# A change to a kernel

A Trainium2 kernel in Tile for eight cores. Each change is traced through the code before it is run; then its result is given, and at the end why.

## The inputs

From the reference program:

~~~python
D_MODEL = 1024
BATCH = 1
SEQ = 1024
DEPTH = 1
CONV_CH = D_MODEL // 2
CONV_WIDTH = 31
DA_HEADS = 4
DA_HEAD_DIM = 64
DA_V_DIM = 2 * DA_HEAD_DIM
ATTN_W = DA_HEADS * DA_V_DIM
N_BRANCH = 2
COL_CONV = 2 * CONV_CH
COL_Q = DA_HEADS * 2 * DA_HEAD_DIM
COL_K = DA_HEADS * 2 * DA_HEAD_DIM
COL_V = ATTN_W
COL_GATE = N_BRANCH * D_MODEL
IN_COLS = COL_CONV + COL_Q + COL_K + COL_V + COL_GATE
N_GROUPS = 4
EXPERTS_PER_GROUP = 8
N_EXPERTS = N_GROUPS * EXPERTS_PER_GROUP
TOP_K_IN_GROUP = 2
D_EXPERT = D_MODEL // 2
Q_BLOCK = 128
ROW_BLOCK = 128
EPS = 1e-6
kernel_name = "hybrid_conv_diffattn_hmoe_block"
_drawn_inputs = setup_float32
def setup_float32(seed: int = 0) -> dict:
    key = jax.random.key(0)
    ks = jax.random.split(key, 26)
    f32 = jnp.float32
    def nrm(k, shape, scale):
        return jax.random.normal(k, shape, f32) * scale
    L, D, C = DEPTH, D_MODEL, CONV_CH
    return {
        "x": nrm(ks[0], (BATCH, SEQ, D), 1.0),
        "attn_norm_g": 1.0 + nrm(ks[1], (L, D), 0.05),
        "w_in": nrm(ks[2], (L, D, IN_COLS), D ** -0.5),
        "conv_dw_w": nrm(ks[3], (L, CONV_WIDTH, C), CONV_WIDTH ** -0.5),
        "conv_dw_b": nrm(ks[4], (L, C), 0.02),
        "conv_ln_g": 1.0 + nrm(ks[5], (L, C), 0.05),
        "conv_ln_b": nrm(ks[6], (L, C), 0.02),
        "w_conv_out": nrm(ks[7], (L, C, D), C ** -0.5),
        "q_norm_g": 1.0 + nrm(ks[8], (L, DA_HEAD_DIM), 0.05),
        "k_norm_g": 1.0 + nrm(ks[9], (L, DA_HEAD_DIM), 0.05),
        "lambda_q1": nrm(ks[10], (L, DA_HEAD_DIM), 0.1),
        "lambda_k1": nrm(ks[11], (L, DA_HEAD_DIM), 0.1),
        "lambda_q2": nrm(ks[12], (L, DA_HEAD_DIM), 0.1),
        "lambda_k2": nrm(ks[13], (L, DA_HEAD_DIM), 0.1),
        "subln_g": 1.0 + nrm(ks[14], (L, DA_V_DIM), 0.05),
        "w_attn_out": nrm(ks[15], (L, ATTN_W, D), ATTN_W ** -0.5),
        "w_out": nrm(ks[16], (L, D, D), D ** -0.5),
        "ffn_norm_g": 1.0 + nrm(ks[17], (L, D), 0.05),
        "w_router_group": nrm(ks[18], (L, D, N_GROUPS), D ** -0.5),
        "b_router_group": nrm(ks[19], (L, N_GROUPS), 0.01),
        "w_router_expert": nrm(ks[20], (L, D, N_EXPERTS), D ** -0.5),
        "b_router_expert": nrm(ks[21], (L, N_EXPERTS), 0.01),
        "w_gate_e": nrm(ks[22], (L, N_EXPERTS, D, D_EXPERT), D ** -0.5),
        "w_up_e": nrm(ks[23], (L, N_EXPERTS, D, D_EXPERT), D ** -0.5),
        "w_down_e": nrm(ks[24], (L, N_EXPERTS, D_EXPERT, D), D_EXPERT ** -0.5),
    }
def setup_float32(seed=0):
    import zlib
    import numpy as np
    out = dict(_drawn_inputs(seed))
    spreads = {}
    factors = {'conv_ln_b': 3.378, 'lambda_q1': 4.68, 'b_router_group': 5.086, 'b_router_expert': 4.785}
    for name, (base, spread) in spreads.items():
        noise = np.random.default_rng([zlib.crc32(name.encode()), seed]).standard_normal(out[name].shape)
        drawn = base * np.exp(spread * noise) if base else spread * noise
        out[name] = __import__('jax').numpy.asarray(drawn.astype(out[name].dtype))
    for name, factor in factors.items():
        out[name] = (out[name] * factor).astype(out[name].dtype)
    return out
def setup_inputs():
    return {k: jnp.asarray(v).astype(jnp.bfloat16) for k, v in setup_float32(0).items()}
~~~

## The kernel

This version passes the check below.

~~~python
import concourse.bass as bass
from concourse import mybir
from concourse.kernels.custom_comms.mesh import (
    tile_mesh_allgather_device,
    tile_mesh_alltoall_device,
    tile_mesh_einops_device,
)
from concourse.masks import make_identity
BF = mybir.dt.bfloat16
F32 = mybir.dt.float32
I32 = mybir.dt.int32
U32 = mybir.dt.uint32
A = mybir.ActivationFunctionType
OP = mybir.AluOpType
AX = mybir.AxisListType
G8 = [list(range(8))]
EPS = 1e-6
NB = 8
def input_shard_spec():
    e = ("core_a", "core_b", "hbm")
    return {
        "w_gate_e": (None, e, None, None),
        "w_up_e": (None, e, None, None),
        "w_down_e": (None, e, None, None),
        "conv_dw_w": (None, None, e),
        "conv_dw_b": (None, e),
    }
def kernel(tc, ins, outs):
    nc = tc.nc
    pid = nc.sync.partition_id()
    V, S, PE, PL = nc.vector, nc.scalar, nc.tensor, nc.gpsimd
    with (
        tc.sbuf_pool(name="const", bufs=1) as cp,
        tc.sbuf_pool(name="big", bufs=1) as bp,
        tc.sbuf_pool(name="wts", bufs=1) as wp,
        tc.sbuf_pool(name="work", bufs=2) as wk,
        tc.psum_pool(name="ps", bufs=1) as pp,
        tc.tile_pool(name="dram", bufs=1, space=bass.MemoryType.DRAM) as dp,
    ):
        def bank(shape, tag, bufs, dt=F32):
            return pp.tile(shape, dt, name="ps_" + tag, tag=tag, bufs=bufs)
        w_in = ins["w_in"][0]
        xin = ins["x"][0]
        x = bp.tile([128, NB, 1024], BF, name="x", offset=0)
        wall = bp.tile([128, 8, 384], BF, name="wall", offset=32768)
        wgt = bp.tile([128, 8, 256], BF, name="wgt", offset=38912)
        def wcol(off, n):
            return w_in[:, bass.ds(off, n)].rearrange("(k p) f -> p k f", p=128)
        def ldx(b):
            nc.sync.dma_start(out=x[:, b, :], in_=xin[b * 128:(b + 1) * 128, :])
        rows = cp.tile([32, 128], BF, name="rows")
        V.memset(rows[:], 0.0)
        S.dma_start(out=rows[0:8, :], in_=ins["attn_norm_g"][0].rearrange("(k p) -> k p", p=128))
        ldx(0)
        ldx(1)
        nc.sync.dma_start(out=wall[:, :, 0:64], in_=wcol(1024 + pid * 64, 64))
        nc.sync.dma_start(out=wall[:, :, 64:128], in_=wcol(1536 + pid * 64, 64))
        nc.sync.dma_start(out=wall[:, :, 192:320], in_=wcol(2048 + (pid // 2) * 128, 128))
        nc.sync.dma_start(out=wall[:, :, 128:192], in_=wcol(pid * 64, 64))
        nc.sync.dma_start(out=wall[:, :, 320:384], in_=wcol(512 + pid * 64, 64))
        for b in range(2, 8):
            ldx(b)
        bc = cp.tile([128, 6, 64], BF, name="bc")
        for i, n in enumerate(["q_norm_g", "k_norm_g"]):
            S.dma_start(out=bc[:, i, :], in_=ins[n][0].partition_broadcast(128))
        cw = cp.tile([32, 128], BF, name="cw")
        V.memset(cw[:], 0.0)
        S.dma_start(out=cw[0:31, 0:64], in_=ins["conv_dw_w"][0])
        S.dma_start(out=cw[1:31, 64:128], in_=ins["conv_dw_w"][0, 0:30, :])
        dwb = cp.tile([1, 64], BF, name="dwb")
        S.dma_start(out=dwb[:], in_=ins["conv_dw_b"][:, :])
        PL.dma_start(out=rows[8:16, :], in_=ins["ffn_norm_g"][0].rearrange("(k p) -> k p", p=128))
        PL.dma_start(out=rows[16:20, :], in_=ins["conv_ln_g"][0].rearrange("(k p) -> k p", p=128))
        PL.dma_start(out=rows[20:24, :], in_=ins["conv_ln_b"][0].rearrange("(k p) -> k p", p=128))
        PL.dma_start(out=rows[24:25, :], in_=ins["subln_g"][:, :])
        for i, n in enumerate(["lambda_q1", "lambda_k1", "lambda_q2", "lambda_k2"]):
            PL.dma_start(out=bc[:, 2 + i, :], in_=ins[n][0].partition_broadcast(128))
        br = cp.tile([128, 36], BF, name="br")
        PL.dma_start(out=br[:, 0:4], in_=ins["b_router_group"][0].partition_broadcast(128))
        PL.dma_start(out=br[:, 4:36], in_=ins["b_router_expert"][0].partition_broadcast(128))
        nc.sync.dma_start(out=wgt[:], in_=wcol(2560 + pid * 256, 256))
        xo = wp.tile([128, 1024], BF, name="xo")
        nc.sync.dma_start(out=xo[:], in_=xin[bass.ds(pid * 128, 128), :])
        wco = bp.tile([128, 4, 1024], BF, name="wco", offset=98304)
        nc.sync.dma_start(out=wco[:], in_=ins["w_conv_out"][0].rearrange("(k p) f -> p k f", p=128))
        wao = bp.tile([128, 4, 1024], BF, name="wao", offset=106496)
        nc.sync.dma_start(out=wao[:], in_=ins["w_attn_out"][0].rearrange("(k p) f -> p k f", p=128))
        wout = bp.tile([128, 8, 1024], BF, name="wout", offset=114688)
        nc.sync.dma_start(out=wout[:], in_=ins["w_out"][0].rearrange("(k p) f -> p k f", p=128))
        wr = wp.tile([128, 8, 36], BF, name="wr")
        nc.sync.dma_start(out=wr[:, :, 0:4], in_=ins["w_router_group"][0].rearrange("(k p) f -> p k f", p=128))
        nc.sync.dma_start(out=wr[:, :, 4:36], in_=ins["w_router_expert"][0].rearrange("(k p) f -> p k f", p=128))
        GO = {0: (48, 56, 64), 1: (72, 80, 88), 2: (40, 32, 24), 3: (0, 8, 16)}
        weg, weu, wed = [], [], []
        ident = cp.tile([128, 128], BF, name="ident")
        make_identity(nc, ident[:])
        ones = cp.tile([128, 128], BF, name="ones")
        V.memset(ones[:], 1.0)
        tri = cp.tile([128, 128], BF, name="tri")
        PL.affine_select(out=tri[:], in_=ones[:], pattern=[[1, 128]], compare_op=OP.is_ge,
                         fill=0.0, base=0, channel_multiplier=-1)
        stri = cp.tile([128, 128], BF, name="stri")
        PL.affine_select(out=stri[:], in_=ones[:], pattern=[[1, 128]], compare_op=OP.is_ge,
                         fill=0.0, base=-1, channel_multiplier=-1)
        negh = cp.tile([128, 16], F32, name="negh")
        V.memset(negh[:], -0.5)
        iota1 = cp.tile([128, 128], F32, name="iota1")
        PL.iota(iota1[:], [[1, 128]], base=1, channel_multiplier=0, allow_small_or_imprecise_dtypes=True)
        iota1b = cp.tile([128, 128], BF, name="iota1b")
        V.tensor_copy(iota1b[:], iota1[:])
        pcol = cp.tile([128, 1], F32, name="pcol")
        PL.iota(pcol[:], [[0, 1]], base=0, channel_multiplier=1, allow_small_or_imprecise_dtypes=True)
        def rsq(out, ssq, n, scale):
            t = wk.tile([128, n], F32, name="rsq_t", tag=f"rsq{n}")
            PL.tensor_scalar(out=t[:], in0=ssq, scalar1=scale, scalar2=EPS, op0=OP.mult, op1=OP.add)
            PL.tensor_tensor(out=out, in0=t[:], in1=negh[:, 0:n], op=OP.pow)
        gat = cp.tile([128, 8], F32, name="gat")
        pt = bank([128, 8], "t", 2, BF)
        PE.transpose(pt[:], rows[0:8, :], ident[0:8, 0:8])
        V.tensor_copy(gat[:], pt[:])
        def fold(w, c0, c1):
            for k in range(8):
                V.tensor_scalar_mul(w[:, k, c0:c1], w[:, k, c0:c1], gat[:, k:k + 1])
        fold(wall, 0, 384)
        def late_consts():
            pt = bank([128, 32], "t", 2, BF)
            PE.transpose(pt[:], rows[:], ident[0:32, 0:32])
            V.tensor_copy(gcol[:], pt[:])
            V.tensor_scalar_mul(gcolh[:], gcol[:], 0.5)
            V.tensor_scalar_mul(subg[:], gcol[:, 24:25], 0.8)
            V.tensor_tensor(out=lp[:], in0=bc[:, 2:6:2, :], in1=bc[:, 3:6:2, :], op=OP.mult)
            V.tensor_reduce(out=ls[:], in_=lp[:], axis=AX.X, op=OP.add)
            S.activation(le[:], ls[:], A.Exp)
            V.tensor_tensor(out=nlam[:], in0=le[:, 1:2], in1=le[:, 0:1], op=OP.subtract)
            V.tensor_scalar_add(nlam[:], nlam[:], -0.2)
            fold(wgt, 0, 256)
        gcol = cp.tile([128, 32], F32, name="gcol")
        gcolh = cp.tile([128, 32], F32, name="gcolh")
        subg = cp.tile([128, 1], F32, name="subg")
        cwt = cp.tile([128, 32], F32, name="cwt")
        wd = cp.tile([128, 16, 64], BF, name="wd")
        id2 = cp.tile([128, 64], BF, name="id2")
        def conv_consts():
            pt2 = bank([128, 32], "t", 2, BF)
            PE.transpose(pt2[:], cw[:], ident[0:32, 0:32])
            V.tensor_copy(cwt[:], pt2[:])
            V.tensor_copy(id2[0:64, :], ident[0:64, 0:64])
            V.tensor_copy(id2[64:128, :], ident[64:128, 64:128])
            for i in range(16):
                j = 30 - 2 * i
                V.tensor_scalar(out=wd[:, i, :], in0=id2[:], scalar1=cwt[:, j:j + 1], scalar2=0.5,
                                op0=OP.mult, op1=OP.mult)
        gqk = cp.tile([128, 64], F32, name="gqk")
        V.scalar_tensor_tensor(out=gqk[:], in0=bc[:, 0, :], scalar=0.125, in1=bc[:, 1, :], op0=OP.mult, op1=OP.mult)
        gmax = cp.tile([128, 1], F32, name="gmax")
        V.tensor_reduce(out=gmax[:], in_=gqk[:], axis=AX.X, op=OP.max, apply_absolute_value=True)
        nbound = cp.tile([128, 1], F32, name="nbound")
        V.tensor_scalar_mul(nbound[:], gmax[:], -64.0)
        lp = cp.tile([128, 2, 64], F32, name="lp")
        ls = cp.tile([128, 2], F32, name="ls")
        le = cp.tile([128, 2], F32, name="le")
        nlam = cp.tile([128, 1], F32, name="nlam")
        hT = bp.tile([128, 8, 1024], BF, name="hT", offset=16384)
        qkT = wp.tile([64, NB, 2, 128], BF, name="qkT", tag="tqk")
        va = wp.tile([128, NB, 193], BF, name="va")
        V.memset(va[:, :, 192:193], 1.0)
        y2 = wp.tile([128, 33 + 1024], BF, name="y2")
        V.memset(y2[:, 0:33], 0.0)
        osend = bp.tile([128, NB, 128], F32, name="osend", offset=0)
        csend = wp.tile([128, NB, 64], BF, name="csend")
        gsend = bp.tile([128, NB, 256], BF, name="gsend", offset=43008)
        ssx = cp.tile([128, 8], F32, name="ssx")
        msx = cp.tile([128, 8], F32, name="msx")
        ems = cp.tile([128, 8], F32, name="ems")
        rx = cp.tile([128, 8], F32, name="rx")
        rxh = cp.tile([128, 8], F32, name="rxh")
        ssq = cp.tile([128, 16], F32, name="ssq")
        rqk = cp.tile([128, 16], F32, name="rqk")
        cps = bank([128, NB, 64], "c", 1)
        pj = {}
        prs = {}
        ths = {}
        def st_t(b):
            p = bank([128, 8, 128], "t", 2, BF)
            for k in range(8):
                PE.transpose(p[:, k, :], x[:, b, k * 128:(k + 1) * 128], ident[:])
            V.tensor_copy(hT[:, :, b * 128:(b + 1) * 128], p[:])
            junk = wk.tile([128, 1024], BF, name="junk", tag="ba")
            c = slice(b, b + 1)
            S.activation(junk[:], x[:, b, :], A.Square, accum_out=ssx[:, c])
            PL.tensor_scalar(out=msx[:, c], in0=ssx[:, c], scalar1=1.0 / 1024, scalar2=EPS, op0=OP.mult, op1=OP.add)
            PL.tensor_tensor(out=rx[:, c], in0=msx[:, c], in1=negh[:, 0:1], op=OP.pow)
            PL.tensor_scalar(out=rxh[:, c], in0=rx[:, c], scalar1=0.5, scalar2=None, op0=OP.mult)
            PL.tensor_scalar(out=ems[:, c], in0=msx[:, c], scalar1=EPS, scalar2=None, op0=OP.mult)
        def st_p(b):
            p = bank([128, 384], "m", 2)
            pj[b] = p
            for k in range(8):
                PE.matmul(p[:], hT[:, k, b * 128:(b + 1) * 128], wall[:, k, :], start=(k == 0), stop=(k == 7))
            sq = wk.tile([128, 128], BF, name="sq")
            for i in range(2):
                S.activation(sq[:, i * 64:(i + 1) * 64], p[:, i * 64:(i + 1) * 64], A.Square,
                             accum_out=ssq[:, 2 * b + i:2 * b + i + 1])
            c = slice(2 * b, 2 * b + 2)
            t = wk.tile([128, 2], F32, name="tqk")
            PL.tensor_scalar(out=t[:], in0=ssq[:, c], scalar1=1.0 / 64, scalar2=ems[:, b:b + 1], op0=OP.mult, op1=OP.add)
            PL.tensor_tensor(out=rqk[:, c], in0=t[:], in1=negh[:, 0:2], op=OP.pow)
            th = wk.tile([128, 64], BF, name="th")
            S.activation(th[:], p[:, 320:384], A.Tanh, scale=rxh[:, b:b + 1])
            S.mul(va[:, b, 0:192], p[:, 128:320], rx[:, b:b + 1])
            ths[b] = th
        def st_c(b):
            p = pj.pop(b)
            th = ths.pop(b)
            yy = wk.tile([128, 2, 64], BF, name="yy")
            V.scalar_tensor_tensor(out=yy[:], in0=th[:].unsqueeze(1).to_broadcast([128, 2, 64]), scalar=1.0,
                                   in1=va[:, b, 0:64].unsqueeze(1).to_broadcast([128, 2, 64]), op0=OP.add, op1=OP.mult)
            qk = wk.tile([128, 2, 64], BF, name="qk")
            V.scalar_tensor_tensor(out=qk[:, 0, :], in0=p[:, 0:64], scalar=rqk[:, 2 * b:2 * b + 1], in1=gqk[:],
                                   op0=OP.mult, op1=OP.mult)
            V.tensor_scalar_mul(qk[:, 1, :], p[:, 64:128], rqk[:, 2 * b + 1:2 * b + 2])
            p2 = bank([128, 3, 128], "t", 2, BF)
            PE.transpose(p2[:, 2, :], yy[:].rearrange("p a c -> p (a c)"), ident[:])
            PE.transpose(p2[0:64, 0, :], qk[:, 0, :], ident[:])
            PE.transpose(p2[0:64, 1, :], qk[:, 1, :], ident[:])
            V.tensor_copy(qkT[:, b, :, :], p2[0:64, 0:2, :])
            V.tensor_copy(y2[0:64, 32 + b * 128:160 + b * 128], p2[0:64, 2, :])
            V.tensor_copy(y2[64:128, 33 + b * 128:161 + b * 128], p2[64:128, 2, :])
        def st_s(b):
            pr = wk.tile([128, NB, 128], BF, name="pr", tag="pr")
            prs[b] = pr
            for g in range(0, b + 1, 4):
                n = min(4, b + 1 - g)
                s = bank([128, 4, 128], "s", 2)
                for j in range(n):
                    PE.matmul(s[:, j, :], qkT[:, g + j, 1, :], qkT[:, b, 0, :], start=True, stop=True)
                S.activation(pr[:, g:g + n, :], s[:, 0:n, :], A.Exp, bias=nbound[:])
            V.tensor_tensor(out=pr[:, b, :], in0=pr[:, b, :], in1=tri[:], op=OP.mult)
        def st_o(b):
            pr = prs.pop(b)
            o = bank([128, 129], "o", 1)
            for kb in range(b + 1):
                PE.matmul(o[:], pr[:, kb, :], va[:, kb, 64:193], start=(kb == 0), stop=(kb == b))
            rl = wk.tile([128, 1], F32, name="rl")
            V.reciprocal(rl[:], o[:, 128:129])
            V.tensor_scalar_mul(osend[:, b, :], o[:, 0:128], rl[:])
        def st_v(b):
            for i in range(16):
                c0 = 32 + b * 128 - 2 * i
                PE.matmul(cps[:, b, :], y2[:, c0:c0 + 128], wd[:, i, :], start=(i == 0), stop=False,
                          skip_group_check=True)
            PE.matmul(cps[:, b, :], ones[0:1, :], dwb[:], start=False, stop=True, skip_group_check=True)
        def st_g(b):
            p = bank([128, 256], "m", 2)
            for k in range(8):
                PE.matmul(p[:], hT[:, k, b * 128:(b + 1) * 128], wgt[:, k, :], start=(k == 0), stop=(k == 7))
            S.activation(gsend[:, b, :], p[:], A.Tanh, scale=rxh[:, b:b + 1])
        crecv = wp.tile([128, 8, 64], BF, name="crecv")
        st_t(0)
        for i in range(10):
            if i + 1 < 8:
                st_t(i + 1)
            if i < 8:
                st_p(i)
            if i == 1:
                conv_consts()
            if i == 2:
                late_consts()
            if 0 <= i - 1 < 8:
                st_c(i - 1)
            if 0 <= i - 2 < 8:
                st_v(i - 2)
            if i == 9:
                V.tensor_copy(csend[:], cps[:])
                tile_mesh_alltoall_device(tc, crecv[:], csend[:], "R p S c -> S p R c", replica_groups=G8)
            if 0 <= i - 1 < 8:
                st_s(i - 1)
            if 0 <= i - 2 < 8:
                st_o(i - 2)
        orecv = bp.tile([128, 8, 128], F32, name="orecv", offset=32*1024)
        tile_mesh_alltoall_device(tc, orecv[:], osend[:], "R p S c -> S p R c", replica_groups=G8)
        for b in range(8):
            st_g(b)
        grecv = wp.tile([128, 8, 256], BF, name="grecv", tag="t4")
        tile_mesh_alltoall_device(tc, grecv[:], gsend[:], "R p S c -> S p R c", replica_groups=G8)
        for e in range(4):
            og, ou, od_ = GO[e]
            weg.append(bp.tile([128, 8, 512], BF, name=f"weg{e}", offset=og * 1024))
            nc.sync.dma_start(out=weg[e][:], in_=ins["w_gate_e"][0, e].rearrange("(k p) f -> p k f", p=128))
            weu.append(bp.tile([128, 8, 512], BF, name=f"weu{e}", offset=ou * 1024))
            nc.sync.dma_start(out=weu[e][:], in_=ins["w_up_e"][0, e].rearrange("(k p) f -> p k f", p=128))
            wed.append(bp.tile([128, 4, 1024], BF, name=f"wed{e}", offset=od_ * 1024))
            nc.sync.dma_start(out=wed[e][:], in_=ins["w_down_e"][0, e].rearrange("(k p) f -> p k f", p=128))
        cr = crecv[:].rearrange("p r c -> p (r c)")
        st = wk.tile([128, 6], F32, name="st")
        V.bn_stats(st[:], cr)
        mv = wk.tile([128, 2], F32, name="mv")
        V.bn_aggr(mv[:], st[:])
        rc = wk.tile([128, 1], F32, name="rc")
        rsq(rc[:], mv[:, 1:2], 1, 1.0)
        cn = wk.tile([128, 512], BF, name="cn")
        V.tensor_scalar(out=cn[:], in0=cr, scalar1=mv[:, 0:1], scalar2=rc[:], op0=OP.subtract, op1=OP.mult)
        pc = bank([128, 4, 128], "t", 2, BF)
        for k in range(4):
            PE.transpose(pc[:, k, :], cn[:, k * 128:(k + 1) * 128], ident[:])
        cT = wp.tile([128, 4, 128], BF, name="cT")
        for k in range(4):
            tt = wk.tile([128, 128], BF, name="tt")
            S.activation(tt[:], pc[:, k, :], A.Tanh, scale=gcolh[:, 16 + k:17 + k], bias=gcolh[:, 20 + k:21 + k])
            zz = wk.tile([128, 128], BF, name="zz")
            V.tensor_scalar(out=zz[:], in0=pc[:, k, :], scalar1=gcol[:, 16 + k:17 + k], scalar2=gcol[:, 20 + k:21 + k],
                            op0=OP.mult, op1=OP.add)
            V.scalar_tensor_tensor(out=cT[:, k, :], in0=tt[:], scalar=1.0, in1=zz[:], op0=OP.add, op1=OP.mult)
        od = wk.tile([128, 4, 128], F32, name="od", tag="fa")
        V.scalar_tensor_tensor(out=od[:], in0=orecv[:, 1:8:2, :], scalar=nlam[:], in1=orecv[:, 0:8:2, :],
                               op0=OP.mult, op1=OP.add)
        od2 = wk.tile([128, 4, 128], F32, name="od2", tag="fb", bufs=1)
        S.activation(od2[:], od[:], A.Square)
        so = wk.tile([128, 4], F32, name="so")
        V.tensor_reduce(out=so[:], in_=od2[:], axis=AX.X, op=OP.add)
        ro = wk.tile([128, 4], F32, name="ro")
        rsq(ro[:], so[:], 4, 1.0 / 128)
        on = wk.tile([128, 4, 128], BF, name="on")
        V.tensor_tensor(out=on[:], in0=od[:], in1=ro[:].unsqueeze(2).to_broadcast([128, 4, 128]), op=OP.mult)
        pa = bank([128, 4, 128], "t", 2, BF)
        for k in range(4):
            PE.transpose(pa[:, k, :], on[:, k, :], ident[:])
        aT = wp.tile([128, 4, 128], BF, name="aT")
        V.tensor_scalar_mul(aT[:], pa[:], subg[:])
        gv = grecv[:].rearrange("p r c -> p (r c)")
        mg = wp.tile([128, 1024], BF, name="mg", tag="ta")
        mT = wp.tile([128, 8, 128], BF, name="mT", tag="tb")
        for hf in range(2):
            sl = slice(hf * 512, (hf + 1) * 512)
            pc2 = bank([128, 512], "m", 2)
            for k in range(4):
                PE.matmul(pc2[:], cT[:, k, :], wco[:, k, sl], start=(k == 0), stop=(k == 3))
            pa2 = bank([128, 512], "s", 2)
            for k in range(4):
                PE.matmul(pa2[:], aT[:, k, :], wao[:, k, sl], start=(k == 0), stop=(k == 3))
            m0 = wk.tile([128, 512], F32, name="m0", tag="fa")
            V.scalar_tensor_tensor(out=m0[:], in0=gv[:, sl], scalar=1.0, in1=pc2[:], op0=OP.add, op1=OP.mult)
            m1 = wk.tile([128, 512], F32, name="m1", tag="fb", bufs=1)
            V.scalar_tensor_tensor(out=m1[:], in0=gv[:, 1024 + hf * 512:1024 + (hf + 1) * 512], scalar=1.0, in1=pa2[:],
                                   op0=OP.add, op1=OP.mult)
            V.scalar_tensor_tensor(out=mg[:, sl], in0=m0[:], scalar=0.5, in1=m1[:], op0=OP.mult, op1=OP.add)
            pm = bank([128, 4, 128], "t", 2, BF)
            for k in range(4):
                PE.transpose(pm[:, k, :], mg[:, hf * 512 + k * 128:hf * 512 + (k + 1) * 128], ident[:])
            S.copy(mT[:, hf * 4:hf * 4 + 4, :], pm[:])
        x2 = wp.tile([128, 1024], F32, name="x2")
        s2 = wk.tile([128, 2], F32, name="s2")
        junk2 = wk.tile([128, 1024], BF, name="junk2", tag="ba")
        for hf in range(2):
            sl = slice(hf * 512, (hf + 1) * 512)
            px = bank([128, 512], "m", 2)
            for k in range(8):
                PE.matmul(px[:], mT[:, k, :], wout[:, k, sl], start=(k == 0), stop=(k == 7))
            V.scalar_tensor_tensor(out=x2[:, sl], in0=px[:], scalar=0.5, in1=xo[:, sl], op0=OP.mult, op1=OP.add)
            S.activation(junk2[:, sl], x2[:, sl], A.Square, accum_out=s2[:, hf:hf + 1])
        s2t = wk.tile([128, 1], F32, name="s2t")
        V.tensor_tensor(out=s2t[:], in0=s2[:, 0:1], in1=s2[:, 1:2], op=OP.add)
        r2 = wk.tile([128, 1], F32, name="r2")
        rsq(r2[:], s2t[:], 1, 1.0 / 1024)
        h2 = wp.tile([128, 1024], BF, name="h2")
        V.tensor_scalar_mul(h2[:], x2[:], r2[:])
        h2d = dp.tile([1024, 1024], BF, name="h2d")
        tile_mesh_allgather_device(tc, h2d[:], h2[:], "R p f -> S (R p) f", replica_groups=G8)
        wrf = wp.tile([128, 8, 36], F32, name="wrf")
        for k in range(8):
            V.tensor_scalar_mul(wrf[:, k, :], wr[:, k, :], gcol[:, 8 + k:9 + k])
        identf = cp.tile([128, 128], F32, name="identf")
        V.tensor_copy(identf[:], ident[:])
        h2T = wp.tile([128, 8, 128], F32, name="h2T", tag="t4")
        for q in range(2):
            ph = bank([128, 4, 128], "s", 2, F32)
            for k in range(4):
                PE.transpose(ph[:, k, :], x2[:, (q * 4 + k) * 128:(q * 4 + k + 1) * 128], identf[:])
            V.tensor_copy(h2T[:, q * 4:q * 4 + 4, :], ph[:])
        pl = bank([128, 36], "m", 2)
        for k in range(8):
            PE.matmul(pl[:], h2T[:, k, :], wrf[:, k, :], start=(k == 0), stop=(k == 7))
        lg = wp.tile([128, 40], F32, name="lg")
        V.memset(lg[:, 4:8], -1e30)
        V.scalar_tensor_tensor(out=lg[:, 0:4], in0=pl[:, 0:4], scalar=r2[:], in1=br[:, 0:4], op0=OP.mult, op1=OP.add)
        V.scalar_tensor_tensor(out=lg[:, 8:40], in0=pl[:, 4:36], scalar=r2[:], in1=br[:, 4:36], op0=OP.mult, op1=OP.add)
        gm = wk.tile([128, 8], F32, name="gm")
        V.max(gm[:], lg[:, 0:8])
        gi = wk.tile([128, 8], U32, name="gi")
        V.max_index(gi[:], gm[:], lg[:, 0:8])
        gif = wk.tile([128, 1], F32, name="gif")
        V.tensor_copy(gif[:], gi[:, 0:1])
        iota8 = cp.tile([128, 4, 8], F32, name="iota8")
        PL.iota(iota8[:], [[1, 4], [0, 8]], base=0, channel_multiplier=0, allow_small_or_imprecise_dtypes=True)
        iota32 = cp.tile([128, 32], F32, name="iota32")
        PL.iota(iota32[:], [[1, 32]], base=0, channel_multiplier=0, allow_small_or_imprecise_dtypes=True)
        ngm = wk.tile([128, 1], F32, name="ngm")
        V.tensor_scalar_mul(ngm[:], gm[:, 0:1], -1.0)
        ge = wk.tile([128, 4], F32, name="ge")
        gs = wk.tile([128, 1], F32, name="gs")
        S.activation(ge[:], lg[:, 0:4], A.Exp, bias=ngm[:], accum_out=gs[:])
        mk = wk.tile([128, 32], F32, name="mk")
        V.tensor_scalar(out=mk[:], in0=iota8[:].rearrange("p a b -> p (a b)"), scalar1=gif[:], scalar2=-1e30,
                        op0=OP.not_equal, op1=OP.mult)
        le2 = wk.tile([128, 32], F32, name="le2")
        V.tensor_tensor(out=le2[:], in0=mk[:], in1=lg[:, 8:40], op=OP.add)
        em = wk.tile([128, 8], F32, name="em")
        V.max(em[:], le2[:])
        ei = wk.tile([128, 8], U32, name="ei")
        V.max_index(ei[:], em[:], le2[:])
        eif = wk.tile([128, 2], F32, name="eif")
        V.tensor_copy(eif[:], ei[:, 0:2])
        nem = wk.tile([128, 1], F32, name="nem")
        V.tensor_scalar_mul(nem[:], em[:, 0:1], -1.0)
        e2 = wk.tile([128, 1], F32, name="e2")
        S.activation(e2[:], em[:, 1:2], A.Exp, bias=nem[:])
        den = wk.tile([128, 1], F32, name="den")
        V.scalar_tensor_tensor(out=den[:], in0=e2[:], scalar=1.0, in1=gs[:], op0=OP.add, op1=OP.mult)
        w1 = wk.tile([128, 1], F32, name="w1")
        V.reciprocal(w1[:], den[:])
        w2 = wk.tile([128, 1], F32, name="w2")
        V.tensor_tensor(out=w2[:], in0=w1[:], in1=e2[:], op=OP.mult)
        wa = wk.tile([128, 32], F32, name="wa")
        V.tensor_scalar(out=wa[:], in0=iota32[:], scalar1=eif[:, 0:1], scalar2=w1[:], op0=OP.is_equal, op1=OP.mult)
        wb = wk.tile([128, 32], F32, name="wb")
        V.tensor_scalar(out=wb[:], in0=iota32[:], scalar1=eif[:, 1:2], scalar2=w2[:], op0=OP.is_equal, op1=OP.mult)
        wsd = wp.tile([128, 8, 4], F32, name="wsd")
        V.tensor_tensor(out=wsd[:].rearrange("p a b -> p (a b)"), in0=wa[:], in1=wb[:], op=OP.add)
        wl = wp.tile([128, 8, 4], F32, name="wl")
        tile_mesh_alltoall_device(tc, wl[:], wsd[:], "R p S c -> S p R c", replica_groups=G8)
        m = wk.tile([128, 8, 4], BF, name="m")
        V.tensor_scalar(out=m[:], in0=wl[:], scalar1=0.0, scalar2=None, op0=OP.is_gt)
        cum = wk.tile([128, 9, 4], BF, name="cum")
        V.memset(cum[:, 0, :], 0.0)
        for b in range(8):
            V.tensor_tensor(out=cum[:, b + 1, :], in0=cum[:, b, :], in1=m[:, b, :], op=OP.add)
        pq = bank([128, 36], "m", 2)
        PE.matmul(pq[:, 0:32], stri[:], m[:].rearrange("p a b -> p (a b)"), start=True, stop=False, skip_group_check=True)
        PE.matmul(pq[:, 0:32], ones[:], cum[:, 0:8, :].rearrange("p a b -> p (a b)"), start=False, stop=True,
                  skip_group_check=True)
        pos = wp.tile([128, 32], F32, name="pos")
        V.scalar_tensor_tensor(out=pos[:], in0=pq[:, 0:32], scalar=1.0, in1=m[:].rearrange("p a b -> p (a b)"),
                               op0=OP.add, op1=OP.mult)
        vals = wp.tile([128, 8, 4, 4], BF, name="vals")
        V.tensor_copy(vals[:, :, :, 0], pcol[:].unsqueeze(2).to_broadcast([128, 8, 4]))
        for b in range(8):
            V.memset(vals[:, b, :, 1], float(b + 1))
        V.tensor_copy(vals[:, :, :, 2], wl[:])
        V.tensor_tensor(out=vals[:, :, :, 3], in0=wl[:], in1=vals[:, :, :, 2], op=OP.subtract)
        yd = dp.tile([1152, 1024], BF, name="yd")
        dump = cp.tile([128, 1], F32, name="dump")
        PL.iota(dump[:], [[0, 1]], base=1152, channel_multiplier=1, allow_small_or_imprecise_dtypes=True)
        zero = wp.tile([128, 1024], BF, name="zero")
        V.memset(zero[:], 0.0)
        for b in range(8):
            nc.sync.dma_start(out=yd[b * 128:(b + 1) * 128, :], in_=zero[:])
        for e in range(4):
            oh = wk.tile([128, 8, 128], BF, name="oh", tag="bb")
            for b in range(8):
                V.tensor_scalar(out=oh[:, b, :], in0=iota1b[:], scalar1=pos[:, b * 4 + e:b * 4 + e + 1], scalar2=None,
                                op0=OP.is_equal)
            pi = bank([128, 4], "c", 1)
            for b in range(8):
                PE.matmul(pi[:], oh[:, b, :], vals[:, b, e, :], start=(b == 0), stop=(b == 7))
            si = wk.tile([128, 4], F32, name="si")
            V.tensor_copy(si[:], pi[:])
            idf = wk.tile([128, 1], F32, name="idf")
            V.scalar_tensor_tensor(out=idf[:], in0=si[:, 1:2], scalar=128.0, in1=si[:, 0:1], op0=OP.mult, op1=OP.add)
            ids = wk.tile([128, 1], I32, name="ids")
            V.tensor_scalar_add(ids[:], idf[:], -128.0)
            emp = wk.tile([128, 1], F32, name="emp")
            V.scalar_tensor_tensor(out=emp[:], in0=si[:, 1:2], scalar=0.0, in1=dump[:], op0=OP.is_equal, op1=OP.mult)
            sid = wk.tile([128, 1], I32, name="sid")
            V.scalar_tensor_tensor(out=sid[:], in0=idf[:], scalar=-128.0, in1=emp[:], op0=OP.add, op1=OP.add)
            wsl = wk.tile([128, 1], F32, name="wsl")
            V.scalar_tensor_tensor(out=wsl[:], in0=si[:, 2:3], scalar=1.0, in1=si[:, 3:4], op0=OP.mult, op1=OP.add)
            V.tensor_scalar_mul(wsl[:], wsl[:], 0.5)
            xe = wk.tile([128, 1024], BF, name="xe", tag="ba")
            PL.memset(xe[:], 0.0)
            PL.indirect_dma_start(out=xe[:], out_offset=None, in_=h2d[:],
                                  in_offset=bass.IndirectOffsetOnAxis(ap=ids[:].bitcast(U32), axis=0),
                                  bounds_check=1023, oob_is_err=False)
            pe_ = bank([128, 8, 128], "t", 2, BF)
            for k in range(8):
                PE.transpose(pe_[:, k, :], xe[:, k * 128:(k + 1) * 128], ident[:])
            xT = wk.tile([128, 8, 128], BF, name="xT", tag="bb")
            V.tensor_tensor(out=xT[:], in0=pe_[:], in1=gcol[:, 8:16].unsqueeze(2).to_broadcast([128, 8, 128]), op=OP.mult)
            pg = bank([128, 4, 128], "m", 2)
            for f in range(4):
                for k in range(8):
                    PE.matmul(pg[:, f, :], weg[e][:, k, f * 128:(f + 1) * 128], xT[:, k, :], start=(k == 0), stop=(k == 7))
            pu = bank([128, 4, 128], "s", 2)
            for f in range(4):
                for k in range(8):
                    PE.matmul(pu[:, f, :], weu[e][:, k, f * 128:(f + 1) * 128], xT[:, k, :], start=(k == 0), stop=(k == 7))
            tg = wk.tile([128, 4, 128], BF, name="tg")
            S.activation(tg[:], pg[:], A.Tanh, scale=0.5)
            sg = wk.tile([128, 4, 128], F32, name="sg", tag="fa")
            V.scalar_tensor_tensor(out=sg[:], in0=tg[:], scalar=1.0, in1=pg[:], op0=OP.add, op1=OP.mult)
            hid = wk.tile([128, 4, 128], BF, name="hid")
            V.tensor_tensor(out=hid[:], in0=sg[:], in1=pu[:], op=OP.mult)
            ye = wk.tile([128, 1024], BF, name="ye", tag="pr")
            for hf in range(2):
                py = bank([128, 512], "o", 1)
                for f in range(4):
                    PE.matmul(py[:], hid[:, f, :], wed[e][:, f, hf * 512:(hf + 1) * 512], start=(f == 0), stop=(f == 3))
                S.mul(ye[:, hf * 512:(hf + 1) * 512], py[:], wsl[:])
            PL.indirect_dma_start(out=yd[:], out_offset=bass.IndirectOffsetOnAxis(ap=sid[:].bitcast(U32), axis=0),
                                  in_=ye[:], in_offset=None, bounds_check=1151, oob_is_err=True, compute_op=OP.add)
        rs = wp.tile([128, 1024], BF, name="rs", tag="ta")
        tile_mesh_einops_device(tc, rs[:], yd[0:1024, :], reduce="R (S p) f -> S p f", op=OP.add, replica_groups=G8)
        fo = wp.tile([128, 1024], BF, name="fo", tag="tb")
        V.tensor_tensor(out=fo[:], in0=rs[:], in1=x2[:], op=OP.add)
        fin = bp.tile([128, 8, 1024], BF, name="fin", offset=114688)
        tile_mesh_allgather_device(tc, fin[:], fo[:], "R p f -> S p R f", replica_groups=G8)
        nc.sync.dma_start(out=outs[0][0].rearrange("(r p) f -> p r f", p=128), in_=fin[:])
~~~

## The check

Each version is built for the chip and then run in the instruction-level simulator with its race detector on. The run must end, and the outputs must be finite and agree with the reference within bounds. A version can fail by a data race, a semaphore race, a deadlock, NaN or inf, wrong values, a read of memory that it has not written, or a refusal by the build. The simulator fills memory that was never written with NaN and refuses most reads of bytes that still belong to an earlier tile. Tile gives a tile its slot at its first write; tiles of one tag take their slots in the order in which the code first writes them, while other ready work may be reordered; a deadlock over slots is found when the kernel is built.

## Change 1, to the kernel above

~~~diff
--- before.py
+++ after.py
@@ -41,13 +41,13 @@
             return pp.tile(shape, dt, name="ps_" + tag, tag=tag, bufs=bufs)
         w_in = ins["w_in"][0]
         xin = ins["x"][0]
-        x = bp.tile([128, NB, 1024], BF, name="x", offset=0)
+        xs = [bp.tile([128, 1024], BF, name=f"x{b}", offset=b * 2048) for b in range(NB)]
         wall = bp.tile([128, 8, 384], BF, name="wall", offset=32768)
         wgt = bp.tile([128, 8, 256], BF, name="wgt", offset=38912)
         def wcol(off, n):
             return w_in[:, bass.ds(off, n)].rearrange("(k p) f -> p k f", p=128)
         def ldx(b):
-            nc.sync.dma_start(out=x[:, b, :], in_=xin[b * 128:(b + 1) * 128, :])
+            nc.sync.dma_start(out=xs[b][:], in_=xin[b * 128:(b + 1) * 128, :])
         rows = cp.tile([32, 128], BF, name="rows")
         V.memset(rows[:], 0.0)
         S.dma_start(out=rows[0:8, :], in_=ins["attn_norm_g"][0].rearrange("(k p) -> k p", p=128))
@@ -55,9 +55,9 @@
         ldx(1)
         nc.sync.dma_start(out=wall[:, :, 0:64], in_=wcol(1024 + pid * 64, 64))
         nc.sync.dma_start(out=wall[:, :, 64:128], in_=wcol(1536 + pid * 64, 64))
+        nc.sync.dma_start(out=wall[:, :, 320:384], in_=wcol(512 + pid * 64, 64))
+        nc.sync.dma_start(out=wall[:, :, 128:192], in_=wcol(pid * 64, 64))
         nc.sync.dma_start(out=wall[:, :, 192:320], in_=wcol(2048 + (pid // 2) * 128, 128))
-        nc.sync.dma_start(out=wall[:, :, 128:192], in_=wcol(pid * 64, 64))
-        nc.sync.dma_start(out=wall[:, :, 320:384], in_=wcol(512 + pid * 64, 64))
         for b in range(2, 8):
             ldx(b)
         bc = cp.tile([128, 6, 64], BF, name="bc")
@@ -67,8 +67,8 @@
         V.memset(cw[:], 0.0)
         S.dma_start(out=cw[0:31, 0:64], in_=ins["conv_dw_w"][0])
         S.dma_start(out=cw[1:31, 64:128], in_=ins["conv_dw_w"][0, 0:30, :])
-        dwb = cp.tile([1, 64], BF, name="dwb")
-        S.dma_start(out=dwb[:], in_=ins["conv_dw_b"][:, :])
+        dwb = cp.tile([128, 64], BF, name="dwb")
+        PL.dma_start(out=dwb[:], in_=ins["conv_dw_b"][0].partition_broadcast(128))
         PL.dma_start(out=rows[8:16, :], in_=ins["ffn_norm_g"][0].rearrange("(k p) -> k p", p=128))
         PL.dma_start(out=rows[16:20, :], in_=ins["conv_ln_g"][0].rearrange("(k p) -> k p", p=128))
         PL.dma_start(out=rows[20:24, :], in_=ins["conv_ln_b"][0].rearrange("(k p) -> k p", p=128))
@@ -118,10 +118,6 @@
         pt = bank([128, 8], "t", 2, BF)
         PE.transpose(pt[:], rows[0:8, :], ident[0:8, 0:8])
         V.tensor_copy(gat[:], pt[:])
-        def fold(w, c0, c1):
-            for k in range(8):
-                V.tensor_scalar_mul(w[:, k, c0:c1], w[:, k, c0:c1], gat[:, k:k + 1])
-        fold(wall, 0, 384)
         def late_consts():
             pt = bank([128, 32], "t", 2, BF)
             PE.transpose(pt[:], rows[:], ident[0:32, 0:32])
@@ -133,7 +129,7 @@
             S.activation(le[:], ls[:], A.Exp)
             V.tensor_tensor(out=nlam[:], in0=le[:, 1:2], in1=le[:, 0:1], op=OP.subtract)
             V.tensor_scalar_add(nlam[:], nlam[:], -0.2)
-            fold(wgt, 0, 256)
+            V.tensor_scalar_mul(wgt[:], wgt[:], 0.5)
         gcol = cp.tile([128, 32], F32, name="gcol")
         gcolh = cp.tile([128, 32], F32, name="gcolh")
         subg = cp.tile([128, 1], F32, name="subg")
@@ -152,6 +148,8 @@
                                 op0=OP.mult, op1=OP.mult)
         gqk = cp.tile([128, 64], F32, name="gqk")
         V.scalar_tensor_tensor(out=gqk[:], in0=bc[:, 0, :], scalar=0.125, in1=bc[:, 1, :], op0=OP.mult, op1=OP.mult)
+        gqe = cp.tile([128, 64], F32, name="gqe")
+        V.tensor_scalar_mul(gqe[:], gqk[:], EPS ** -0.5)
         gmax = cp.tile([128, 1], F32, name="gmax")
         V.tensor_reduce(out=gmax[:], in_=gqk[:], axis=AX.X, op=OP.max, apply_absolute_value=True)
         nbound = cp.tile([128, 1], F32, name="nbound")
@@ -171,9 +169,7 @@
         gsend = bp.tile([128, NB, 256], BF, name="gsend", offset=43008)
         ssx = cp.tile([128, 8], F32, name="ssx")
         msx = cp.tile([128, 8], F32, name="msx")
-        ems = cp.tile([128, 8], F32, name="ems")
         rx = cp.tile([128, 8], F32, name="rx")
-        rxh = cp.tile([128, 8], F32, name="rxh")
         ssq = cp.tile([128, 16], F32, name="ssq")
         rqk = cp.tile([128, 16], F32, name="rqk")
         cps = bank([128, NB, 64], "c", 1)
@@ -183,15 +179,14 @@
         def st_t(b):
             p = bank([128, 8, 128], "t", 2, BF)
             for k in range(8):
-                PE.transpose(p[:, k, :], x[:, b, k * 128:(k + 1) * 128], ident[:])
-            V.tensor_copy(hT[:, :, b * 128:(b + 1) * 128], p[:])
+                PE.transpose(p[:, k, :], xs[b][:, k * 128:(k + 1) * 128], ident[:])
+            V.tensor_tensor(out=hT[:, :, b * 128:(b + 1) * 128], in0=p[:],
+                            in1=gat[:].unsqueeze(2).to_broadcast([128, 8, 128]), op=OP.mult)
             junk = wk.tile([128, 1024], BF, name="junk", tag="ba")
             c = slice(b, b + 1)
-            S.activation(junk[:], x[:, b, :], A.Square, accum_out=ssx[:, c])
-            PL.tensor_scalar(out=msx[:, c], in0=ssx[:, c], scalar1=1.0 / 1024, scalar2=EPS, op0=OP.mult, op1=OP.add)
+            S.activation(junk[:], xs[b][:], A.Square, scale=0.03125, accum_out=ssx[:, c])
+            PL.tensor_scalar(out=msx[:, c], in0=ssx[:, c], scalar1=EPS, scalar2=None, op0=OP.add)
             PL.tensor_tensor(out=rx[:, c], in0=msx[:, c], in1=negh[:, 0:1], op=OP.pow)
-            PL.tensor_scalar(out=rxh[:, c], in0=rx[:, c], scalar1=0.5, scalar2=None, op0=OP.mult)
-            PL.tensor_scalar(out=ems[:, c], in0=msx[:, c], scalar1=EPS, scalar2=None, op0=OP.mult)
         def st_p(b):
             p = bank([128, 384], "m", 2)
             pj[b] = p
@@ -199,14 +194,14 @@
                 PE.matmul(p[:], hT[:, k, b * 128:(b + 1) * 128], wall[:, k, :], start=(k == 0), stop=(k == 7))
             sq = wk.tile([128, 128], BF, name="sq")
             for i in range(2):
-                S.activation(sq[:, i * 64:(i + 1) * 64], p[:, i * 64:(i + 1) * 64], A.Square,
+                S.activation(sq[:, i * 64:(i + 1) * 64], p[:, i * 64:(i + 1) * 64], A.Square, scale=0.125 * EPS ** -0.5,
                              accum_out=ssq[:, 2 * b + i:2 * b + i + 1])
             c = slice(2 * b, 2 * b + 2)
             t = wk.tile([128, 2], F32, name="tqk")
-            PL.tensor_scalar(out=t[:], in0=ssq[:, c], scalar1=1.0 / 64, scalar2=ems[:, b:b + 1], op0=OP.mult, op1=OP.add)
+            PL.tensor_scalar(out=t[:], in0=ssq[:, c], scalar1=msx[:, b:b + 1], scalar2=None, op0=OP.add)
             PL.tensor_tensor(out=rqk[:, c], in0=t[:], in1=negh[:, 0:2], op=OP.pow)
             th = wk.tile([128, 64], BF, name="th")
-            S.activation(th[:], p[:, 320:384], A.Tanh, scale=rxh[:, b:b + 1])
+            S.activation(th[:], p[:, 320:384], A.Tanh, scale=rx[:, b:b + 1])
             S.mul(va[:, b, 0:192], p[:, 128:320], rx[:, b:b + 1])
             ths[b] = th
         def st_c(b):
@@ -216,9 +211,10 @@
             V.scalar_tensor_tensor(out=yy[:], in0=th[:].unsqueeze(1).to_broadcast([128, 2, 64]), scalar=1.0,
                                    in1=va[:, b, 0:64].unsqueeze(1).to_broadcast([128, 2, 64]), op0=OP.add, op1=OP.mult)
             qk = wk.tile([128, 2, 64], BF, name="qk")
-            V.scalar_tensor_tensor(out=qk[:, 0, :], in0=p[:, 0:64], scalar=rqk[:, 2 * b:2 * b + 1], in1=gqk[:],
+            V.scalar_tensor_tensor(out=qk[:, 0, :], in0=p[:, 0:64], scalar=rqk[:, 2 * b:2 * b + 1], in1=gqe[:],
                                    op0=OP.mult, op1=OP.mult)
-            V.tensor_scalar_mul(qk[:, 1, :], p[:, 64:128], rqk[:, 2 * b + 1:2 * b + 2])
+            V.tensor_scalar(out=qk[:, 1, :], in0=p[:, 64:128], scalar1=rqk[:, 2 * b + 1:2 * b + 2],
+                            scalar2=EPS ** -0.5, op0=OP.mult, op1=OP.mult)
             p2 = bank([128, 3, 128], "t", 2, BF)
             PE.transpose(p2[:, 2, :], yy[:].rearrange("p a c -> p (a c)"), ident[:])
             PE.transpose(p2[0:64, 0, :], qk[:, 0, :], ident[:])
@@ -247,36 +243,40 @@
         def st_v(b):
             for i in range(16):
                 c0 = 32 + b * 128 - 2 * i
-                PE.matmul(cps[:, b, :], y2[:, c0:c0 + 128], wd[:, i, :], start=(i == 0), stop=False,
+                PE.matmul(cps[:, b, :], y2[:, c0:c0 + 128], wd[:, i, :], start=(i == 0), stop=(i == 15),
                           skip_group_check=True)
-            PE.matmul(cps[:, b, :], ones[0:1, :], dwb[:], start=False, stop=True, skip_group_check=True)
         def st_g(b):
             p = bank([128, 256], "m", 2)
             for k in range(8):
                 PE.matmul(p[:], hT[:, k, b * 128:(b + 1) * 128], wgt[:, k, :], start=(k == 0), stop=(k == 7))
-            S.activation(gsend[:, b, :], p[:], A.Tanh, scale=rxh[:, b:b + 1])
+            S.activation(gsend[:, b, :], p[:], A.Tanh, scale=rx[:, b:b + 1])
         crecv = wp.tile([128, 8, 64], BF, name="crecv")
-        st_t(0)
-        for i in range(10):
-            if i + 1 < 8:
-                st_t(i + 1)
-            if i < 8:
-                st_p(i)
-            if i == 1:
-                conv_consts()
-            if i == 2:
-                late_consts()
-            if 0 <= i - 1 < 8:
-                st_c(i - 1)
-            if 0 <= i - 2 < 8:
-                st_v(i - 2)
-            if i == 9:
-                V.tensor_copy(csend[:], cps[:])
-                tile_mesh_alltoall_device(tc, crecv[:], csend[:], "R p S c -> S p R c", replica_groups=G8)
-            if 0 <= i - 1 < 8:
-                st_s(i - 1)
-            if 0 <= i - 2 < 8:
-                st_o(i - 2)
+        V.tensor_scalar_mul(wall[:, :, 320:384], wall[:, :, 320:384], 0.5)
+        ET = mybir.EngineType
+        with tc.manual_schedule(engines={ET.PE, ET.Activation, ET.DVE, ET.Pool}):
+            st_t(0)
+            st_t(1)
+            for i in range(10):
+                if i < 8:
+                    st_p(i)
+                if i + 2 < 8:
+                    st_t(i + 2)
+                if i == 1:
+                    conv_consts()
+                if i == 2:
+                    late_consts()
+                if 0 <= i - 1 < 8:
+                    st_c(i - 1)
+                if 0 <= i - 2 < 8:
+                    st_v(i - 2)
+                if i == 9:
+                    V.tensor_tensor(out=csend[:], in0=cps[:], in1=dwb[:].unsqueeze(1).to_broadcast([128, NB, 64]),
+                                    op=OP.add)
+                if 0 <= i - 1 < 8:
+                    st_s(i - 1)
+                if 0 <= i - 2 < 8:
+                    st_o(i - 2)
+        tile_mesh_alltoall_device(tc, crecv[:], csend[:], "R p S c -> S p R c", replica_groups=G8)
         orecv = bp.tile([128, 8, 128], F32, name="orecv", offset=32*1024)
         tile_mesh_alltoall_device(tc, orecv[:], osend[:], "R p S c -> S p R c", replica_groups=G8)
         for b in range(8):
~~~

### Trace

1. The diff, hunk by hunk.
 - `x` [128,8,1024] becomes eight tiles `xs[b]` at offset `b * 2048`; `ldx` writes `xs[b][:]`.
 - The order of three `wall` column DMAs on the sync queue changes.
 - `dwb` grows from [1,64] to [128,64] and is loaded by a broadcast DMA on `PL`.
 - `fold` goes, for `wall` and `wgt`; `wgt` is now multiplied by 0.5 in `late_consts`.
 - `gqe` = `gqk` × `EPS ** -0.5` is new; `ems` and `rxh` go.
 - `st_t` multiplies `gat` into `hT`, and the Square takes scale 0.03125.
 - `st_p` and `st_c` have new scales; `st_v` loses its bias matmul; `st_g` uses `rx`.
 - `wall` columns 320:384 are halved; the loop enters `tc.manual_schedule` for four engines; `st_t` runs two blocks ahead; `csend` becomes an add with `dwb`; the first alltoall moves behind the loop.

2. Placement of `xs`. Each tile is 1024 × 2 = 2048 bytes, so `xs[0]` is 0–2048 and `xs[7]` ends at 16384, where `hT` starts. `osend` is 8 × 128 × 4 = 4096 bytes at 0, so of the `xs` tiles it overlaps `xs[0]` and `xs[1]` only. Does `st_o(0)`, the first writer of `osend`, come before a reader of those two in the fixed order? `st_t(0)` and `st_t(1)` stand before the loop, and `st_o(0)` runs at i=2. Their transposes and Squares are earlier on PE and ScalarE. With one 16384-byte `x` that write would have needed `st_t(7)`, issued at i=5; the split removes that cycle. The name `x2` occurs in `bp` and later in `wp`, but these are separate pools with separate slots.

3. The `wall` DMAs still cover 0:64, 64:128, 128:192, 192:320 and 320:384, so all 384 columns are written before `st_p(0)` reads `wall[:, k, :]`. The halving stands before the block and reads columns its DMA wrote, and Tile tracks the dependence to the matmul. `orecv` at 32768–36864 overlaps `wall` and is first written by an alltoall after `st_p(7)`.

4. `dwb`. The sharded bias is [1,64]; `[0]` gives 64 values, broadcast to 128 partitions as `q_norm_g` is. All partitions are written before the add. Bytes per partition remain 128, since a one-partition tile already reserved its bytes on all partitions. The add has one PSUM tensor (`cps`) and one SBUF tensor, within the limit of one PSUM tensor input that the Trainium skill's PSUM page gives for VectorE. Value: before, `ones[0:1]` times `dwb` added the bias to every row; the add gives the same.

5. `st_v` without the last matmul. For b=0, i=0 has start, i=15 has stop. Does start for b=1 clear something needed? It clears the bits of the bank, not the data, and group 0 has ended after sixteen consecutive matmuls. The Trainium skill's PSUM page makes only interleaved groups lose sums, so 0 to 7 all keep their columns, 64 × 4 = 256 bytes each, 2048 in all.

6. Gain and gate scales. The old form multiplied weight row k·128+p by `gat[p,k]`; the new one multiplies `hT[p,k,:]` by `gat[:].unsqueeze(2)`, the same product. `gat` is written by `V.tensor_copy(gat[:], pt[:])` before the block. Operand shapes are [128,8,128] each; one input is in PSUM. `th` was tanh of p·rx/2; now p carries 0.5 from `wall` and the scale is `rx`. `gsend` likewise takes its 0.5 from `wgt`, whose halving at i=2 precedes `st_g`.

7. RMS arithmetic. (0.03125)² = 1/1024, so `ssx` holds the mean and `msx` = mean + EPS as before. For q, the scale squared is 1/(64·EPS), so t = (ssq/64 + EPS·msx)/EPS. Its power −0.5 is the old `rqk` times EPS^0.5, about 1e-3. Is that factor paid back on both sides? q uses `gqe`, carrying 1000; k uses `scalar2=EPS ** -0.5`. Both restore it. `nbound` still uses the unscaled `gqk`, which is the right bound because the scores are unchanged. Squares near 1.6e4 are finite in bf16, and the sums are fp32. A per-partition `scalar1` next to an immediate `scalar2` also occurs in `mk`, and the VectorE page allows both kinds of scalar.

8. Leftover reads of removed names: `ems`, `rxh`, `x[` and `fold`. `st_t`, `st_p` and `st_g` use `msx`, `rx`, `xs`; `late_consts` no longer calls `fold`. `xT` and `xo` are other tiles. None is left.

9. Fixed order against slots. Could program order on four engines need a slot that a later instruction frees?
 - Tag "m", two banks: at i=0 `st_p(0)`; at i=1 `st_p(1)`, then `st_c(0)` frees bank 0; at i=2 `st_p(2)` takes it. At i=7 `st_p(7)` needs bank of 5, freed by `st_c(5)` at i=6.
 - Tag "t", two banks: each user ends in a VectorE read straight after its transposes. `st_t(0)`, `st_t(1)`, then `st_t(2)` needs the copy of `st_t(0)`, earlier. Constants and `p2` do the same.
 - "s": the Exp follows its matmuls; "o": `reciprocal` and the multiply follow at once; "c": only `cps` in the block.
 - "pr", two slots: at i=3 `st_s(2)` needs the slot of 0, freed by `st_o(0)` at i=2. At i=8 `st_s(7)` needs that of 5, freed at i=7.
 - `th`: `st_p(2)` needs the slot of 0, freed by `st_c(0)` at i=1.
 Every release is earlier in code order.

10. Data order inside the block. `st_s(0)` at i=1 follows `st_c(0)`, which writes `qkT`; `st_v(0)` at i=2 follows `conv_consts` at i=1 and reads `y2` columns 2 to 159, written by the memset and `st_c(0)`. `st_v(7)` at i=9 precedes the `csend` add, and `st_s(8)` does not exist because i−1=8 fails the test. `late_consts` waits on DMAs issued before the block that depend on nothing inside it. The alltoall after the loop reads a finished `csend`.

11. Space grows by `gqe`, 256 bytes, while `ems` and `rxh` leave; no sum is needed.

12. Weighing: no certain fault follows. The riskiest access is the first `osend` write under fixed order, closed by `offset=b * 2048` together with `st_t(1)` before the loop. What remains open is how `tc.manual_schedule` treats its neighbours, which no printed line shows. The forecast is a pass.

Verdict before the run: it passes the check (chance of passing: 80 in 100).

### Result

The version passed the check.

## Why change 1 passed

A near version deadlocked:

~~~text
concourse.bass_interp.DeadlockException: Deadlock detected!
Tile osend_211 (needed by I-435, InstTensorScalarPtr from kernel.py::242) is waiting for a slot of tag 'offset=0 bytes=4096 bufs=1 align_bytes=32' of pool 'big' (bufs=1); live tiles on the bytes of that tag's free slots: x_113.
Tile wed2_999 (needed by I-1000, InstDMACopy from kernel.py::293) is waiting for a slot of tag 'offset=24576 bytes=8192 bufs=1 align_bytes=32' of pool 'big' (bufs=1); live tiles on the bytes of that tag's free slots: hT_205.
[cut]
~~~

From that version to this one:

~~~diff
--- before.py
+++ after.py
@@ -42,5 +42,5 @@
         w_in = ins["w_in"][0]
         xin = ins["x"][0]
-        x = bp.tile([128, NB, 1024], BF, name="x", offset=0)
+        xs = [bp.tile([128, 1024], BF, name=f"x{b}", offset=b * 2048) for b in range(NB)]
         wall = bp.tile([128, 8, 384], BF, name="wall", offset=32768)
         wgt = bp.tile([128, 8, 256], BF, name="wgt", offset=38912)
@@ -48,5 +48,5 @@
             return w_in[:, bass.ds(off, n)].rearrange("(k p) f -> p k f", p=128)
         def ldx(b):
-            nc.sync.dma_start(out=x[:, b, :], in_=xin[b * 128:(b + 1) * 128, :])
+            nc.sync.dma_start(out=xs[b][:], in_=xin[b * 128:(b + 1) * 128, :])
         rows = cp.tile([32, 128], BF, name="rows")
         V.memset(rows[:], 0.0)
@@ -180,10 +180,10 @@
             p = bank([128, 8, 128], "t", 2, BF)
             for k in range(8):
-                PE.transpose(p[:, k, :], x[:, b, k * 128:(k + 1) * 128], ident[:])
+                PE.transpose(p[:, k, :], xs[b][:, k * 128:(k + 1) * 128], ident[:])
             V.tensor_tensor(out=hT[:, :, b * 128:(b + 1) * 128], in0=p[:],
                             in1=gat[:].unsqueeze(2).to_broadcast([128, 8, 128]), op=OP.mult)
             junk = wk.tile([128, 1024], BF, name="junk", tag="ba")
             c = slice(b, b + 1)
-            S.activation(junk[:], x[:, b, :], A.Square, scale=0.03125, accum_out=ssx[:, c])
+            S.activation(junk[:], xs[b][:], A.Square, scale=0.03125, accum_out=ssx[:, c])
             PL.tensor_scalar(out=msx[:, c], in0=ssx[:, c], scalar1=EPS, scalar2=None, op0=OP.add)
             PL.tensor_tensor(out=rx[:, c], in0=msx[:, c], in1=negh[:, 0:1], op=OP.pow)
~~~

The fragile place is the fixed engine order together with the shared bytes at offset 0 of pool `big`. `osend` is 8 × 128 × 4 = 4096 bytes there, and `st_o(0)` writes it first, at i=2. Tile's rule, which the message states, is that a tile gets a slot only when no live tile holds its bytes.

In the near version the one tile `x` covers 16384 bytes from 0 and stays live until `st_t(7)`, issued at i=5. Inside `tc.manual_schedule` VectorE keeps code order, so the write to `osend` at i=2 waits for reads of `x` that stand behind it: `st_t(5)` at i=3 to `st_t(7)` at i=5 share the two "t" banks with `st_c`, VectorE has to empty those banks, and VectorE is held at the `osend` write. The message names the wait at the head of this cycle: `osend_211`, needed by I-435, waits, with live tile `x_113`. The second line, `wed2_999` blocked by `hT_205`, is likely a consequence, since `hT` is still needed by the stalled block.

The line `offset=b * 2048` splits the bytes. Of the `xs` tiles `osend` then overlaps only `xs[0]` and `xs[1]`, last read by `st_t(0)` and `st_t(1)`, both before the loop. In the kernel before change 1 the single `x` stood too; there no `tc.manual_schedule` stood around the loop, so the scheduler could take the later `st_t` work ahead of that write.

On a chip. No chip run of this version is shown, and a pass in the simulator leaves that open.

The trace in hindsight. The forecast was right. Step 2 decided it: of the `xs` tiles it put `osend` over `xs[0]` and `xs[1]` only, placed the first write at i=2, and named the cycle a 16384-byte `x` would have made through `st_t(7)` at i=5. The near version's message shows the wait of `osend` on `x` in that cycle. Step 9 followed the PSUM tags, "pr" and `th` in code order; it did not list the other `wk` tiles of the block, `junk`, `sq`, `t`, `yy`, `qk` and `rl`, whose last accesses also stand in code order before the write that reuses their slot.

Step 12's open doubt, how `tc.manual_schedule` treats its neighbours, is settled for the build and the simulator by the pass. Step 10's remark that the DMAs issued earlier wait on nothing inside the block holds in the code: they fill `rows`, `bc` and `wgt`, whose bytes no earlier tile held.

To carry over. When a loop is put under a fixed engine order, check each tile placed on another's bytes: the last read of every live tile there must not depend on the new tile's first write or on work that stands, in code order, behind that write on its engine. A tile that spans all iterations holds all its bytes until its last one.
